# A change to a kernel

A Trainium2 kernel in raw Bass. Each change is traced through the code before it is run; then its result is given, and at the end why.

## The inputs

From the reference program:

~~~python
D_MODEL = 1024
BATCH = 1
SEQ = 1024
DEPTH = 2
GRID_W = 64
CTX_LEN = 256
EPS = 1e-6
NEG_INF = -1e30
HEAD_DIM = 64
N_Q_HEADS = (D_MODEL // 2) // HEAD_DIM
N_KV_HEADS = N_Q_HEADS // 4
Q_GROUP = N_Q_HEADS // N_KV_HEADS
WINDOW = 128
BLOCK = 128
ROPE_BASE = 10000.0
ATT_WIDTH = N_Q_HEADS * HEAD_DIM
KV_WIDTH = N_KV_HEADS * HEAD_DIM
GM_WIDTH = D_MODEL // 2
GM_GROUPS = 8
GM_GROUP_DIM = GM_WIDTH // GM_GROUPS
CHUNK = 128
Q_END = ATT_WIDTH
KV_END = Q_END + 2 * KV_WIDTH
IN_WIDTH = KV_END + 2 * GM_WIDTH
MIX_WIDTH = ATT_WIDTH + GM_WIDTH
POOL_SIZES = (2, 4, 8, 16)
POOL_GROUPS = len(POOL_SIZES)
POOL_GROUP_DIM = D_MODEL // POOL_GROUPS
D_FF_DENSE = 256 * ((8 * D_MODEL // 3 + 255) // 256)
N_EXPERTS = 8
TOP_K = 2
D_FF_EXPERT = 7 * D_MODEL // 2
N_EVEN = (DEPTH + 1) // 2
N_ODD = DEPTH // 2
kernel_name = "hybrid_window_gmlp_pool_moe_dit"
_drawn_inputs = setup_inputs
def setup_inputs(seed: int = 0) -> dict:
    key = jax.random.key(seed)
    ks = jax.random.split(key, 24)
    D = D_MODEL
    f32 = jnp.float32
    nrm = lambda k, shp, s: jax.random.normal(k, shp, f32) * s
    return {
        "x": nrm(ks[0], (BATCH, SEQ, D), 1.0),
        "c": nrm(ks[1], (BATCH, D), 1.0),
        "ctx": nrm(ks[2], (BATCH, CTX_LEN, D), 1.0),
        "c_ctx": nrm(ks[3], (D,), 1.0),
        "w_ada": nrm(ks[4], (DEPTH, D, 6 * D), D ** -0.5),
        "b_ada": nrm(ks[5], (DEPTH, 6 * D), 0.02),
        "w_in": nrm(ks[6], (N_EVEN, D, IN_WIDTH), D ** -0.5),
        "attn_sink": nrm(ks[7], (N_EVEN, N_Q_HEADS), 1.0),
        "gm_gain": 1.0 + nrm(ks[8], (N_EVEN, GM_WIDTH), 0.1),
        "gm_w_s": nrm(ks[9], (N_EVEN, GM_GROUPS, CHUNK, CHUNK), CHUNK ** -0.5),
        "gm_b_s": 1.0 + nrm(ks[10], (N_EVEN, GM_GROUPS, CHUNK), 0.1),
        "w_out": nrm(ks[11], (N_EVEN, MIX_WIDTH, D), MIX_WIDTH ** -0.5),
        "ffn_w_gate": nrm(ks[12], (N_EVEN, D, D_FF_DENSE), D ** -0.5),
        "ffn_w_up": nrm(ks[13], (N_EVEN, D, D_FF_DENSE), D ** -0.5),
        "ffn_w_down": nrm(ks[14], (N_EVEN, D_FF_DENSE, D), D_FF_DENSE ** -0.5),
        "pool_w": nrm(ks[15], (N_ODD, POOL_GROUPS, POOL_GROUP_DIM, POOL_GROUP_DIM), POOL_GROUP_DIM ** -0.5),
        "pool_scale": 1.0 + nrm(ks[16], (N_ODD, D), 0.1),
        "router_w": nrm(ks[17], (N_ODD, D, N_EXPERTS), D ** -0.5),
        "moe_w_gate": nrm(ks[18], (N_ODD, N_EXPERTS, D, D_FF_EXPERT), D ** -0.5),
        "moe_w_up": nrm(ks[19], (N_ODD, N_EXPERTS, D, D_FF_EXPERT), D ** -0.5),
        "moe_w_down": nrm(ks[20], (N_ODD, N_EXPERTS, D_FF_EXPERT, D), D_FF_EXPERT ** -0.5),
        "final_gain": 1.0 + nrm(ks[21], (D,), 0.1),
    }
def setup_inputs(seed=0):
    import zlib
    import numpy as np
    out = dict(_drawn_inputs(seed))
    spreads = {}
    factors = {'attn_sink': 31.127}
    for name, (base, spread) in spreads.items():
        noise = np.random.default_rng([zlib.crc32(name.encode()), seed]).standard_normal(out[name].shape)
        drawn = base * np.exp(spread * noise) if base else spread * noise
        out[name] = __import__('jax').numpy.asarray(drawn.astype(out[name].dtype))
    for name, factor in factors.items():
        out[name] = (out[name] * factor).astype(out[name].dtype)
    return out
~~~

## The kernel

This version passes the check below. Parts that the changes do not touch are left out, as marked.

~~~python
from contextlib import ExitStack
import numpy as np
import concourse.bass as bass
from concourse import mybir
P = 128
D = 1024
SEQ = 1024
CTX_LEN = 256
DEPTH = 2
GRID_W = 64
EPS = 1e-6
NEG_INF = -1e30
HEAD = 64
Q_HEADS = D // 2 // HEAD
# ... lines 15 to 26 left out
KD = D // P
TX = SEQ // P
TC = CTX_LEN // P
CHUNK_FF = 256
FB = CHUNK_FF // P
TOKENS = 512
TILES_PASS = TOKENS // P
# ... lines 34 to 39 left out
def constants():
# ... lines 41 to 52 left out
    for g, w in enumerate(POOL_SIZES):
        for i in range(SEQ):
            lo, hi = max(i - w // 2, 0), min(i + (w - 1 - w // 2), SEQ - 1) + 1
# ... lines 56 to 71 left out
    def sem(name):
        used.append(nc.alloc_semaphore(f"{phase}_{name}"))
        return used[-1]
    ctx.callback(clear)
    return sem
def modulation_phase(nc, mod, dram, keep):
    F, R = mybir.dt.float32, mybir.dt.float32r
    ACT, ALU = mybir.ActivationFunctionType, mybir.AluOpType
    ctx = ExitStack()
    with ctx:
        def sb(n, s, d=F):
            return ctx.enter_context(nc.sbuf_tensor(f"mod_{n}", s, d))
# ... lines 84 to 88 left out
        sem = phase_semaphores(nc, ctx, "mod")
# ... lines 90 to 106 left out
        small_ld, x_ld = sem("small_ld"), [sem(f"x_ld{i}") for i in range(3)]
# ... lines 108 to 111 left out
        turned, whole, rounded, split = sem("turned"), sem("whole"), sem("rounded"), sem("split")
# ... lines 113 to 173 left out
        def _(act):
# ... lines 175 to 184 left out
            for t in range(TX + TC):
                act.activation(x_sb[:, t, :], x_sb[:, t, :], ACT.Copy, scale=rstd[:, t:t + 1]).then_inc(normed, 1)
            act.wait_ge(col_out, CHUNKS)
            i = 0
            for first, tiles, col in GROUPS:
                w = tiles * P
                for k in range(KD):
                    act.wait_ge(turned, i + 1)
                    if i >= 2:
                        act.wait_ge(split, i - 1)
# ... lines 195 to 198 left out
                    act.activation(keep["x_hi"][:, k, first * P:first * P + w], x_full[:, i % 2, 0:w], ACT.Copy)\
                       .then_inc(rounded, 1)
                    i += 1
        @block.vector
        def _(dve):
# ... lines 204 to 231 left out
            for first, tiles, _ in GROUPS:
                for k in range(KD):
                    dve.wait_ge(rounded, i + 1)
                    here = slice(first * P, (first + tiles) * P)
                    dve.tensor_tensor(keep["x_lo"][:, k, here], x_full[:, i % 2, 0:tiles * P],
                                      keep["x_hi"][:, k, here].bitcast(F), ALU.subtract).then_inc(split, 1)
                    i += 1
def projection_phase(nc, w_in, dram, keep):
    F, R = mybir.dt.float32, mybir.dt.float32r
    ACT, ALU = mybir.ActivationFunctionType, mybir.AluOpType
    ctx = ExitStack()
    with ctx:
        def sb(n, s, d=F):
            return ctx.enter_context(nc.sbuf_tensor(f"proj_{n}", s, d))
# ... lines 246 to 250 left out
        sem = phase_semaphores(nc, ctx, "proj")
        W = 256
        raw = [sb(f"raw{i}", [P, KD, W]) for i in range(2)]
# ... lines 254 to 264 left out
        rounded, split, mm, turned, turned_out, ready, chain, squared = (
            sem(n) for n in ("rounded", "split", "mm", "turned", "turned_out", "ready", "chain", "squared"))
# ... lines 267 to 275 left out
        def _(sp):
            rows = w_in.rearrange("a (k p) f -> p (a k) f", p=P)
            for i, piece in enumerate(PIECES):
                if i >= 2:
                    sp.wait_ge(split, i - 1)
# ... lines 281 to 297 left out
        def _(pe):
# ... lines 299 to 308 left out
            for u, (i, t) in enumerate(UNITS):
                pe.wait_ge(split, i + 1)
# ... lines 311 to 324 left out
        def _(act):
            def round_piece(i):
# ... lines 327 to 329 left out
                act.activation(w_hi[i % 2][:, :, :], raw[i % 2][:, :, :], ACT.Copy).then_inc(rounded, 1)
            def copy_turned(u):
# ... lines 332 to 334 left out
                if piece[0] == "q":
                    to = keep["q_t"][:, 2 * int(piece[1]):2 * int(piece[1]) + 2, t * P:(t + 1) * P]
                    act.activation(to, turn_ps[i % 2][:, :, :], ACT.Copy, scale=float(HEAD) ** -0.5).then_inc(turned_out, 1)
                else:
                    act.activation(keep["k_t"][:, t * P:(t + 1) * P], turn_ps[i % 2][:, 0, :], ACT.Copy).then_inc(turned_out, 1)
# ... lines 340 to 359 left out
        def _(dve):
# ... lines 361 to 365 left out
            def rest(i):
                dve.wait_ge(rounded, i + 1)
                dve.tensor_tensor(w_lo[i % 2][:, :, :], raw[i % 2][:, :, :], w_hi[i % 2][:, :, :].bitcast(F), ALU.subtract)\
                   .then_inc(split, 1)
# ... lines 370 to 385 left out
            for u, (i, t) in enumerate(UNITS):
# ... lines 387 to 397 left out
                if PIECES[i] != "kv":
                    rotate(u, t, 4, to[:, :]).then_inc(ready, 1)
                    dve.wait_ge(ready, n + 1)
                    dve.sem_inc(left["dve"], 1)
# ... lines 402 to 410 left out
def attention_phase(nc, sink, w_ada, dram, keep):
    F = mybir.dt.float32
    ACT, ALU, AX = mybir.ActivationFunctionType, mybir.AluOpType, mybir.AxisListType
    ctx = ExitStack()
    with ctx:
        def sb(n, s, d=F):
            return ctx.enter_context(nc.sbuf_tensor(f"att_{n}", s, d))
# ... lines 418 to 422 left out
        sem = phase_semaphores(nc, ctx, "att")
# ... lines 424 to 453 left out
        def place(h):
            side = h // (Q_HEADS // 2)
# ... lines 456 to 481 left out
        def _(pe):
# ... lines 483 to 509 left out
            def value(g, quarter):
                n, h = STEPS[g * GROUP]
                first, last, _ = band(n)
                side = h // (Q_HEADS // 2)
                cols = slice(side * HEAD, (side + 1) * HEAD)
# ... lines 515 to 594 left out
        def _(act):
# ... lines 596 to 619 left out
            def copy_turned(s):
# ... lines 621 to 626 left out
                act.activation(prob_t[g % 2][:, 0:(last - first) // P, h, :],
                               near_t[:, 0:last - first].rearrange("p (a q) -> p a q", q=P), ACT.Copy).then_inc(near_copied, 1)
# ... lines 629 to 639 left out
def modulation_rest_phase(nc, b_ada, w_out, dram, keep):
    F = mybir.dt.float32
    ACT, ALU = mybir.ActivationFunctionType, mybir.AluOpType
    ctx = ExitStack()
    with ctx:
        def sb(n, s):
            return ctx.enter_context(nc.sbuf_tensor(f"rest_{n}", s, F))
        sem = phase_semaphores(nc, ctx, "rest")
# ... lines 648 to 657 left out
        KB = 2
        BLOCKS = KD // KB
        raw = [sb(f"raw{i}", [P, KB, D]) for i in range(2)]
        raw_ld, rounded, split = [sem(f"raw_ld{i}") for i in range(2)], sem("rounded"), sem("split")
        block = ctx.enter_context(nc.Block())
        @block.sync
        def _(sp):
# ... lines 665 to 672 left out
            for b in range(BLOCKS):
                if b >= 2:
                    sp.wait_ge(split, b - 1)
                sp.dma_start(raw[b % 2][:, :, :], blocks[:, b * KB:(b + 1) * KB, :]).then_inc(raw_ld[b % 2], 16)
# ... lines 677 to 695 left out
        def _(act):
            for b in range(BLOCKS):
                act.wait_ge(raw_ld[b % 2], 16 * (b // 2 + 1))
                act.activation(keep["w_out_hi"][:, b * KB:(b + 1) * KB, :], raw[b % 2][:, :, :], ACT.Copy).then_inc(rounded, 1)
        @block.vector
        def _(dve):
# ... lines 702 to 709 left out
            for b in range(BLOCKS):
                dve.wait_ge(rounded, b + 1)
                dve.tensor_tensor(keep["w_out_lo"][:, b * KB:(b + 1) * KB, :], raw[b % 2][:, :, :],
                                  keep["w_out_hi"][:, b * KB:(b + 1) * KB, :].bitcast(F), ALU.subtract).then_inc(split, 1)
            dve.wait_ge(col_mm, 1)
            for at, i in enumerate(columns):
                layer, vec = REST_VECTORS[i]
                cols = keep["ffn_cols"] if layer == 0 else keep["moe_cols"]
                slot, added = {3: (1, 0.0), 4: (0, 1.0), 5: (2, 0.0)}[vec]
                dve.scalar_tensor_tensor(cols[:, slot, :], col_ps[:, at, :], added, col_bias[:, at, :], ALU.add, ALU.add)
def mixer_output_phase(nc, gm, dram, keep):
    F, R = mybir.dt.float32, mybir.dt.float32r
    ACT, ALU = mybir.ActivationFunctionType, mybir.AluOpType
    ctx = ExitStack()
    with ctx:
        def sb(n, s, d=F):
            return ctx.enter_context(nc.sbuf_tensor(f"mix_{n}", s, d))
# ... lines 727 to 731 left out
        sem = phase_semaphores(nc, ctx, "mix")
# ... lines 733 to 751 left out
        ld, x_ld = sem("ld"), [sem(f"x_ld{i}") for i in range(2)]
# ... lines 753 to 765 left out
        def _(sp):
# ... lines 767 to 769 left out
            for t in range(TX):
                if t >= 2:
                    sp.wait_ge(x_ok, t - 1)
                sp.dma_start(x_in[t % 2][:, :], x_tiles[t]).then_inc(x_ld[t % 2], 16)
# ... lines 774 to 782 left out
        def _(pe):
# ... lines 784 to 803 left out
            def project(t):
# ... lines 805 to 807 left out
                for half in range(2):
                    bank = y_ps[2 * (t % 2) + half]
                    cols = slice(half * 512, (half + 1) * 512)
# ... lines 811 to 821 left out
        def _(act):
            for i in range(2):
                act.wait_ge(w_turned, i + 1)
                act.activation(w_s_t[:, 4 * i:4 * i + 4, :], turn_ps[i][:, :, :], ACT.Copy).then_inc(w_copied, 1)
# ... lines 826 to 835 left out
            def norm(t):
# ... lines 837 to 845 left out
                act.activation(x_norm[t % 2][:, :], x_new[t % 2][:, :], ACT.Copy, scale=srstd[:, t:t + 1]).then_inc(x_normed, 1)
# ... lines 847 to 852 left out
        def _(dve):
# ... lines 854 to 867 left out
            def gate(g):
                cols = slice(g * HEAD, (g + 1) * HEAD)
# ... lines 870 to 872 left out
            def rest_cat(t):
                for half in range(2):
                    dve.wait_ge(cat_rounded, 2 * t + half + 1)
                    dve.tensor_tensor(cat_lo[t % 2][:, 4 * half:4 * half + 4, :], by_feature(t, half),
                                      cat_hi[t % 2][:, 4 * half:4 * half + 4, :].bitcast(F), ALU.subtract).then_inc(cat_split, 1)
            def add(t):
                dve.wait_ge(y_mm, t + 1)
                if t:
                    dve.wait_ge(x_ok, t)
                for half in range(2):
                    x = dve.tensor_tensor(gated[:, half * 512:(half + 1) * 512], y_ps[2 * (t % 2) + half][:, :],
                                          keep["gate0"][:, half * 512:(half + 1) * 512], ALU.mult)
                x.then_inc(y_read, 1)
                dve.wait_ge(y_read, t + 1)
                dve.wait_ge(x_ld[t % 2], 16 * (t // 2 + 1))
                if t >= 2:
                    dve.wait_ge(x_st[t % 2], 32 * (t // 2))
                    dve.wait_ge(x_normed, t - 1)
                dve.tensor_tensor(x_new[t % 2][:, :], gated[:, :], x_in[t % 2][:, :], ALU.add).then_inc(x_ok, 1)
# ... lines 892 to 906 left out
def pool_phase(nc, pool_w, pool_scale, ident, dram):
    F = mybir.dt.float32
    ACT, ALU = mybir.ActivationFunctionType, mybir.AluOpType
    ctx = ExitStack()
    with ctx:
        def sb(n, s, d=F):
            return ctx.enter_context(nc.sbuf_tensor(f"pool_{n}", s, d))
# ... lines 914 to 918 left out
        sem = phase_semaphores(nc, ctx, "pool")
        G = len(POOL_SIZES)
        GD = D // G
# ... lines 922 to 971 left out
        def _(pe):
            def difference(t):
# ... lines 974 to 977 left out
                for g in range(G):
                    cols = slice(g * GD, (g + 1) * GD)
# ... lines 980 to 1016 left out
        def _(act):
# ... lines 1018 to 1037 left out
            def norm(t):
# ... lines 1039 to 1043 left out
                act.activation(x_norm[t % 2][:, :], x[:, t, :], ACT.Copy, scale=rstd[:, TX + t:TX + t + 1]).then_inc(normed, 1)
# ... lines 1045 to 1056 left out
        def _(dve):
# ... lines 1058 to 1079 left out
            for t in range(TX):
# ... lines 1081 to 1083 left out
                for half in range(2):
                    cols = slice(half * 512, (half + 1) * 512)
# ... lines 1086 to 1091 left out
def routing_phase(nc, router_w, dram, keep):
    F, I = mybir.dt.float32, mybir.dt.int32
    ACT, ALU, AX = mybir.ActivationFunctionType, mybir.AluOpType, mybir.AxisListType
    ctx = ExitStack()
    with ctx:
        def sb(n, s, d=F):
            return ctx.enter_context(nc.sbuf_tensor(f"route_{n}", s, d))
# ... lines 1099 to 1103 left out
        sem = phase_semaphores(nc, ctx, "route")
        E = N_EXPERTS
        router = sb("router", [P, KD, E])
        before = sb("before", [P, P])
        ones = sb("ones", [P, P])
        expert_of = sb("expert_of", [P, E])
# ... lines 1110 to 1118 left out
        either = sb("either", [P, TX, E])
# ... lines 1120 to 1142 left out
        x_ld = [sem(f"x_ld{g}") for g in range(2)]
# ... lines 1144 to 1149 left out
        def _(sp):
            for g in range(2):
                sp.dma_start(x[:, 4 * g:4 * g + 4, :], dram["xn"][g * TOKENS:(g + 1) * TOKENS, :].rearrange("(t p) d -> p t d", p=P))\
                  .then_inc(x_ld[g], 16)
            for to, name in ((before[:, :], "before"), (ones[:, :], "ones"), (keep["tokens"][:, :], "tokens")):
                sp.dma_start(to, dram[name]).then_inc(ld, 16)
            sp.dma_start(expert_of[:, :], dram["count_up"][0:E].partition_broadcast(P)).then_inc(ld, 16)
# ... lines 1157 to 1167 left out
        def _(pe):
# ... lines 1169 to 1176 left out
            for g in range(2):
                pe.wait_ge(x_ld[g], 16)
# ... lines 1179 to 1207 left out
        def _(dve):
# ... lines 1209 to 1233 left out
            dve.tensor_tensor(gap[:, :], best[:, :, 1], best[:, :, 0], ALU.subtract).then_inc(gap_ok, 1)
# ... lines 1235 to 1287 left out
def output_phase(nc, final_gain, dram, keep, out):
    F = mybir.dt.float32
    ACT, ALU = mybir.ActivationFunctionType, mybir.AluOpType
    ctx = ExitStack()
    with ctx:
        def sb(n, s, d=F):
            return ctx.enter_context(nc.sbuf_tensor(f"out_{n}", s, d))
        sem = phase_semaphores(nc, ctx, "out")
# ... lines 1296 to 1303 left out
        x_ld = [sem(f"x_ld{t}") for t in range(TX)]
# ... lines 1305 to 1308 left out
        def _(sp):
            sp.dma_start(gain[:, :], final_gain.partition_broadcast(P)).then_inc(ld, 16)
            for t in range(TX):
                sp.dma_start(x[:, t, :], dram["x3"][t * P:(t + 1) * P, :]).then_inc(x_ld[t], 16)
# ... lines 1313 to 1334 left out
        def _(dve):
            def add(t):
                dve.wait_ge(x_ld[t], 16)
                dve.wait_ge(y_ld[t], 16 * TOP_K)
                for i in range(TOP_K):
                    dve.scalar_tensor_tensor(x[:, t, :], y[:, t, i, :], keep["weight"][:, i, t:t + 1], x[:, t, :],
                                             ALU.mult, ALU.add).then_inc(chain if i == 0 else x_ok, 1)
                    if i == 0:
                        dve.wait_ge(chain, t + 1)
# ... lines 1344 to 1359 left out
def expert_mlp_phase(nc, name, shape, weights, columns, ident, rows_of, y_rows, table, prepare=None, gate_row=None):
    F, R = mybir.dt.float32, mybir.dt.float32r
    ACT, ALU, AX = mybir.ActivationFunctionType, mybir.AluOpType, mybir.AxisListType
    passes, C = shape
    gate_w, up_w, down_w = weights
    ctx = ExitStack()
    with ctx:
        def sb(n, s, d=F):
# ... lines 1368 to 1383 stand in the diff
        x_full = h_full
        h = [sb(f"h{i}", [P, FB, 2, TOKENS], R) for i in range(2)]
        y_t = sb("y_t", [P, KD, TOKENS])
        y_out = sb("y_out", [P, 2, D])
        g_ps = [ps(f"g{f}") for f in range(FB)]
        u_ps = [ps(f"u{f}") for f in range(FB)]
        y_ps = [ps(f"y{i}") for i in range(4)]
        x_ps = [g_ps[0], u_ps[0], g_ps[1], u_ps[1]]
        g_loaded, u_loaded, d_loaded, x_loaded, all_stored = (sem(n) for n in ("g_ld", "u_ld", "d_ld", "x_ld", "all_st"))
        y_stored = [sem(f"y_st{i}") for i in range(2)]
        g_rounded, u_rounded, d_rounded = (sem(n) for n in ("g_rnd", "u_rnd", "d_rnd"))
        g_split, u_split, d_split = (sem(n) for n in ("g_spl", "u_spl", "d_spl"))
        x_turned, x_rounded, x_whole, x_split = (sem(n) for n in ("x_t", "x_rnd", "x_wh", "x_spl"))
        g_done, u_done, silu_done, h_whole, h_rounded, h_split = (sem(n) for n in ("g_mm", "u_mm", "silu", "h_wh", "h_rnd", "h_spl"))
        halves_added, y_whole = sem("halves"), sem("y_wh")
        y_done, y_added, y_turned, y_left, y_right = (sem(n) for n in ("y_mm", "y_add", "y_t2", "y_l", "y_r"))
        gate_loaded = sem("gate_ld") if table is not None else None
        gate_all = y_t[:, 0:2, :].rearrange("p a b -> p (a b)")
        def few(width):
            return table is not None and width == P
        W0, U0, X0, H0, Y0, A0, T0, O0 = 1, 2 * FB, KD, FB, 2 * KD, 4, KD, TILES_PASS
        block = ctx.enter_context(nc.Block())
        def each_pass(eng, body):
# ... lines 1407 to 1410 left out
            with eng.Fori(0, passes) as p:
# ... lines 1412 to 1458 left out
        def parity(p, c):
            return (c if table is not None else p * C + c) % 2
        def chunk_pairs(eng, p, first, last, body):
            pairs = (last - first + 1) // 2
            with eng.Fori(0, pairs) as i:
                body(2 * i + first, parity(p, first))
                body(2 * i + first + 1, parity(p, first + 1))
            for c in range(first + 2 * pairs, last + 1):
                body(c, parity(p, c))
        @block.sync
        def _(sp):
            def pick(w, expert, lo_row, rows, lo_col, cols):
# ... lines 1471 to 1487 stand in the diff
                    return 0
# ... lines 1489 to 1512 stand in the diff
                    rows_of(pool, p, t, x_rows[:, t, :]).then_inc(x_loaded, 16)
# ... lines 1514 to 1521 stand in the diff
            each_pass(pool, one_pass)
        @block.tensor
        def _(pe):
            pe.sem_inc(u_done, U0)
            pe.sem_inc(y_done, Y0)
            def turn_rows(p, k):
                if k == 0:
                    pe.wait_ge(x_loaded, (p + 1) * TILES_PASS * 16)
# ... lines 1530 to 1545 left out
            def hidden(p, c, par, width, narrow):
# ... lines 1547 to 1549 left out
                for f in range(FB):
                    for bank, w_hi, w_lo, split, freed, done in (
                            (g_ps[f], g_hi[par], g_lo[par], g_split, silu_done, g_done),
                            (u_ps[f], u_hi[par], u_lo[par], u_split, h_whole, u_done)):
                        if f == 0:
                            pe.wait_ge(split, n + W0 + 1)
# ... lines 1556 to 1560 left out
            def down(p, c, par, width, narrow, ready_next=False):
# ... lines 1562 to 1567 left out
                pe.wait_ge(d_split, n + W0 + 1)
                pe.wait_ge(h_split, (n + 1) * FB + H0)
                for db in range(KD):
                    if ready_next and db < KD - 4:
                        turn_rows(p + 1, db + 4)
                    pe.wait_ge(y_added, n * KD + db - 3 + A0)
                    for f in range(FB):
                        wh, wl = (w[:, f, db * P:(db + 1) * P] for w in (d_hi[par], d_lo[par]))
                        last = product(y_ps[db % 4], wh, wl, h[par][:, f, :, :], width, narrow, f == 0, f == FB - 1)
                    last.then_inc(y_done, 1)
# ... lines 1578 to 1591 left out
            def hidden_few(p, c, par, first, count):
                n = p * C + c
                early = type(c) is int and c < 2
                if first == 0:
                    if early and c == 0:
                        pe.wait_ge(x_split, (p + 1) * KD + 2)
                    pe.wait_ge(g_split, n + W0 + 1)
                    pe.wait_ge(u_split, n + W0 + 1)
# ... lines 1600 to 1607 left out
                if first + count == KD:
                    last.then_inc(u_done, FB)
# ... lines 1610 to 1617 left out
            def down_few(p, c, par):
# ... lines 1619 to 1623 left out
                pe.wait_ge(d_split, n + W0 + 1)
# ... lines 1625 to 1628 left out
                for half in range(2):
                    cols = slice(half * 512, (half + 1) * 512)
                    for f in range(FB):
# ... lines 1632 to 1634 left out
                        pe.matmul(y_ps[half][:, :], hh, d_hi[par][:, f, cols], start=first and f == 0, stop=False)
                        pe.matmul(y_ps[half][:, :], hh, d_lo[par][:, f, cols], start=False, stop=False)
                        last = pe.matmul(y_ps[half][:, :], hl, d_hi[par][:, f, cols], start=False, stop=final and f == FB - 1)
                last.then_inc(y_done, KD)
            def pass_of_few(p):
                def step(c, par):
                    hidden_few(p, c, par, 0, KD // 2)
                    turn_few(p, c - 1, 1 - par)
                    hidden_few(p, c, par, KD // 2, KD // 2)
                    down_few(p, c - 1, 1 - par)
                hidden_few(p, 0, parity(p, 0), 0, KD)
                step(1, parity(p, 1))
                chunk_pairs(pe, p, 2, C - 1, step)
                turn_few(p, C - 1, parity(p, C - 1))
                down_few(p, C - 1, parity(p, C - 1))
                pe.sem_inc(y_turned, KD)
            def one_pass(p, width, narrow):
# ... lines 1652 to 1654 left out
                hidden(p, 0, parity(p, 0), width, narrow)
                def step(c, par):
                    hidden(p, c, par, width, narrow)
                    down(p, c - 1, 1 - par, width, narrow)
                chunk_pairs(pe, p, 1, C - 1, step)
                down(p, C - 1, parity(p, C - 1), width, narrow, has_next(p))
                turn_result(p, width)
            for k in range(KD):
                turn_rows(0, k)
            each_width(pe, "pe", one_pass)
        @block.scalar
        def _(act):
            act.sem_inc(silu_done, H0)
            act.sem_inc(y_left, O0)
            for i in range(2):
                act.sem_inc(y_stored[i], 16)
# ... lines 1671 to 1677 stand in the diff
            def round_u(p, c, par):
                n = p * C + c
                round_up(n, par, raw_u, u_hi, u_loaded, u_rounded, u_done, (n - 1) * FB + U0)
            def round_d(p, c, par):
                n = p * C + c
                round_up(n, par, raw_d, d_hi, d_loaded, d_rounded, y_done, (n - 1) * KD + Y0)
            def silu(p, c, f, width, narrow):
# ... lines 1685 to 1693 left out
            def round_hidden(p, c, par, f, width):
                n = p * C + c
                act.wait_ge(h_whole, n * FB + f + 1 + H0)
                act.wait_ge(y_done, (n - 1) * KD + Y0)
                act.activation(h[par][:, f, 0, 0:width], h_full[:, f, 0:width], ACT.Copy).then_inc(h_rounded, 1)
            def ready_tokens(p):
                act.wait_ge(u_done, p * C * FB + U0)
                act.wait_ge(h_split, p * C * FB + H0)
                for k in range(KD):
# ... lines 1703 to 1707 left out
                    act.activation(x[:, k, 0, :], x_full[:, k % 2, :], ACT.Copy).then_inc(x_rounded, 1)
            def silu_few(p, c, par):
                act.wait_ge(u_done, (p * C + c + 1) * FB + U0)
                act.activation(h_full[:, par, 0:CHUNK_FF], g_ps[par][:, 0:CHUNK_FF], ACT.Silu).then_inc(silu_done, FB)
            def round_few(p, c, par):
                n = p * C + c
                act.wait_ge(g_done, (n + 1) * FB)
                act.wait_ge(y_done, (n - 1) * KD + Y0)
                act.activation(h[par][:, :, 0, 0:P], u_ps[par][:, 0:CHUNK_FF].rearrange("p (f q) -> p f q", f=FB), ACT.Copy)\
                   .then_inc(h_rounded, FB)
# ... lines 1718 to 1731 stand in the diff
                act.dma_start(y_rows(p, 0), y_out[:, 0, :]).then_inc(y_stored[0], 16)
                for t in range(1, TILES_PASS):
                    act.wait_ge(y_stored[t % 2], (p * (TILES_PASS // 2) + t // 2 + 1) * 16)
                    act.sem_inc(y_stored[t % 2], 16)
            def one_pass(p, width, narrow):
                if few(width):
                    pass_of_few(p)
                    return
                if table is not None:
                    act.sem_inc(gate_loaded, 16)
                def step(c, par, round_next=True):
                    if round_next:
                        round_g(p, c + 1, 1 - par)
                    silu(p, c, 0, width, narrow)
                    if round_next:
                        round_u(p, c + 1, 1 - par)
                    round_hidden(p, c, par, 0, width)
                    silu(p, c, 1, width, narrow)
                    round_hidden(p, c, par, 1, width)
                    round_d(p, c, par)
                chunk_pairs(act, p, 0, C - 2, step)
                step(C - 1, parity(p, C - 1), has_next(p))
# ... lines 1754 to 1756 left out
                for t in range(TILES_PASS):
                    if t < tiles:
                        act.wait_ge(y_turned, p * KD + 2 * t + 1 + T0)
                        act.wait_ge(y_stored[t % 2], (p * (TILES_PASS // 2) + t // 2 + 1) * 16)
                        act.activation(y_out[:, t % 2, 0:D // 2], y_ps[2 * t % 4][:, :], ACT.Copy)\
# ... lines 1762 to 1765 left out
                    else:
                        act.wait_ge(y_stored[t % 2], (p * (TILES_PASS // 2) + t // 2 + 1) * 16)
                        act.sem_inc(y_stored[t % 2], 16)
            if table is None:
                ready_tokens(0)
            round_g(0, 0, 0)
# ... lines 1772 to 1778 left out
            act.sem_inc(all_stored, 1)
        @block.vector
        def _(dve):
            if table is not None:
                dve.memset(y_t[:, :, :], 0.0).then_inc(y_added, A0)
                dve.wait_ge(y_added, A0)
            else:
# ... lines 1786 to 1791 stand in the diff
            dve.sem_inc(y_right, O0)
# ... lines 1793 to 1803 stand in the diff
                n = p * C + c
                dve.wait_ge(g_done, n * FB + f + 1)
                dve.wait_ge(h_split, n * FB + f - FB + 1 + H0)
                add_halves(h_full[:, f, 0:width], g_ps[f], width)
            def add_up(p, c, f, width):
                dve.wait_ge(u_done, (p * C + c) * FB + f + 1 + U0)
                add_halves(h_full[:, f, TOKENS // 2:TOKENS // 2 + width], u_ps[f], width)
            def whole(p, c, f, width, narrow):
# ... lines 1812 to 1817 left out
                dve.wait_ge(u_done, n * FB + f + 1 + U0)
                dve.tensor_tensor(h_full[:, f, 0:width], h_full[:, f, 0:width], up, ALU.mult)\
                   .then_inc(h_whole, 1)
            def rest_hidden(p, c, par, f, width):
                n = p * C + c
                dve.wait_ge(h_rounded, n * FB + f + 1)
                dve.tensor_tensor(h[par][:, f, 1, 0:width], h_full[:, f, 0:width], h[par][:, f, 0, 0:width].bitcast(F),
                                  ALU.subtract).then_inc(h_split, 1)
            def add(p, c, db, cols, first=False):
                n = p * C + c
                dve.wait_ge(y_done, n * KD + db + 1 + Y0)
                gate = columns[:, 2, db:db + 1]
                if first:
                    dve.tensor_scalar(y_t[:, db, 0:cols], y_ps[db % 4][:, 0:cols], gate, None, ALU.mult)\
                       .then_inc(y_added, 1)
                else:
                    dve.wait_ge(y_added, (n - 1) * KD + db + 1 + A0)
                    dve.scalar_tensor_tensor(y_t[:, db, 0:cols], y_ps[db % 4][:, 0:cols], gate,
                                             y_t[:, db, 0:cols], ALU.mult, ALU.add).then_inc(y_added, 1)
            def split_tokens(p, k):
                dve.wait_ge(x_rounded, p * KD + k + 1)
                dve.tensor_tensor(x[:, k, 1, :], x_full[:, k % 2, :], x[:, k, 0, :].bitcast(F),
                                  ALU.subtract).then_inc(x_split, 1)
            def whole_few(p, c, par):
                n = p * C + c
                dve.wait_ge(silu_done, (n + 1) * FB + H0)
                gated = h_full[:, par, 0:CHUNK_FF]
                dve.tensor_tensor(gated, gated, g_ps[par][:, CHUNK_FF:2 * CHUNK_FF], ALU.mult).then_inc(h_whole, FB)
            def rest_few(p, c, par):
                dve.wait_ge(h_rounded, (p * C + c + 1) * FB)
                dve.tensor_tensor(h[par][:, :, 1, 0:P], u_ps[par][:, 0:CHUNK_FF].rearrange("p (f q) -> p f q", f=FB),
                                  h[par][:, :, 0, 0:P].bitcast(F), ALU.subtract).then_inc(h_split, FB)
            def pass_of_few(p):
                dve.sem_inc(halves_added, 2 * C * FB)
                def step(c, par):
# ... lines 1853 to 1858 stand in the diff
                    split_tokens(p + 1, k)
                dve.wait_ge(y_done, (p + 1) * C * KD + Y0)
                dve.wait_ge(gate_loaded, (p + 1) * 16)
                dve.wait_ge(y_stored[0], (p * (TILES_PASS // 2) + 1) * 16)
                for half in range(2):
                    cols = slice(half * 512, (half + 1) * 512)
                    last = dve.tensor_tensor(y_out[:, 0, cols], y_ps[half][:, :], gate_all[:, cols], ALU.mult)
                last.then_inc(y_right, TILES_PASS)
                dve.sem_inc(y_added, C * KD)
                dve.sem_inc(y_whole, 1)
            def one_pass(p, width, narrow):
# ... lines 1870 to 1872 left out
                cols = 2 * width if narrow else width
                if not narrow and table is not None:
                    dve.sem_inc(halves_added, 2 * C * FB)
                def step(c, par, share=2, rest_next=True):
                    if narrow:
                        add_gate(p, c, 0, width)
                    if rest_next:
                        rest_g(p, c + 1, 1 - par)
                    if narrow:
                        add_up(p, c, 0, width)
                    whole(p, c, 0, width, narrow)
                    if narrow:
                        add_gate(p, c, 1, width)
                        rest_hidden(p, c, par, 0, width)
                    if rest_next:
                        rest_u(p, c + 1, 1 - par)
                    if narrow:
                        add_up(p, c, 1, width)
                    else:
                        rest_hidden(p, c, par, 0, width)
                    whole(p, c, 1, width, narrow)
                    if share == 1:
                        dve.wait_ge(y_turned, p * KD + T0)
                    if share:
                        for db in range(2):
# ... lines 1898 to 1904 stand in the diff
                chunk_pairs(dve, p, 2, C - 2, step)
                step(C - 1, parity(p, C - 1), 2, has_next(p))
                if has_next(p):
                    split_tokens(p + 1, 0)
                    split_tokens(p + 1, 1)
                for db in range(KD):
                    if has_next(p) and db + 2 < KD:
                        split_tokens(p + 1, db + 2)
                    add(p, C - 1, db, cols)
                if narrow:
                    dve.wait_ge(y_added, (p + 1) * C * KD + A0)
                    dve.tensor_tensor(y_t[:, :, 0:width], y_t[:, :, 0:width], y_t[:, :, width:cols], ALU.add)\
                       .then_inc(y_whole, 1)
                else:
                    dve.wait_ge(y_added, (p + 1) * C * KD + A0)
                    dve.sem_inc(y_whole, 1)
# ... lines 1921 to 1935 left out
def backbone(nc, a, tables, out):
    F, R, I = mybir.dt.float32, mybir.dt.float32r, mybir.dt.int32
# ... lines 1938 to 1942 left out
    with outer:
        outer.enter_context(nc.allow_non_contiguous_dma(reason="small vectors and tables, one number to a partition"))
        def sb(stack, n, s, d=F):
            return stack.enter_context(nc.sbuf_tensor(n, s, d))
# ... lines 1947 to 1962 left out
        with left:
# ... lines 1964 to 1966 left out
            with right:
                with tokens_side:
                    for name in ("x_hi", "x_lo"):
                        keep[name] = tokens_side.enter_context(nc.sbuf_tensor(name, [P, KD, SEQ + CTX_LEN], R))
# ... lines 1971 to 2001 left out
        def slot_tile(pool, p, t, to):
            pool.tensor_copy(keep["token_now"][:, t:t + 1], keep["token_of"][:, bass.ds(p * TILES_PASS + t, 1)]).then_inc(picked, 1)
            pool.wait_ge(picked, p * TILES_PASS + t + 1)
            pool.sem_inc(gathered, 1)
# ... lines 2006 to 2029 left out
~~~

## The check

Each version is built for the chip and then run in the instruction-level simulator with its race detector on. The run must end, and the outputs must be finite and agree with the reference within bounds. A version can fail by a data race, a semaphore race, a deadlock, NaN or inf, wrong values, a read of memory that it has not written, or a refusal by the build. The simulator fills memory that was never written with NaN and refuses most reads of bytes that still belong to an earlier tile. The race detector takes semaphore waits and drains, with what follows from them, as order. Queue order serves between TensorE's matmuls and transposes, except in the row-tile case below; on another engine it does not order a compute instruction's write after an earlier compute instruction's read, whatever the distance. It also counts as data races, when nothing orders them, two engines on one PSUM bank and 32-partition quadrant, reads included; two matmuls from different row tiles of one tiling mode into one bank and quadrant; and two Pool instructions in which different Q7 cores both read or both write the same 16 partitions, the cores being counted from each operand's start partition. A wait on an engine's compute instruction covers its earlier compute instructions. Most reads of SBUF or PSUM bytes last written under another tensor's name are refused, padding included.

## Change 1, to the kernel above

~~~diff
--- before.py
+++ after.py
@@ -1368,16 +1368,17 @@
             return ctx.enter_context(nc.sbuf_tensor(f"{name}_{n}", s, d))
         def ps(n):
             return ctx.enter_context(nc.psum_tensor(f"{name}_{n}", [P, TOKENS], F))
+        def in_place(n, s):
+            raw = nc.alloc_sbuf_tensor_at(f"{name}_raw_{n}", s, F, offset=nc.sbuf_base)
+            return sb(n, s, R), raw
         sem = phase_semaphores(nc, ctx, name)
-        raw_g = sb("raw_g", [P, KD, CHUNK_FF])
-        raw_u = sb("raw_u", [P, KD, CHUNK_FF])
-        raw_d = sb("raw_d", [P, FB, D])
         gu_hi = [sb(f"gu_hi{i}", [P, KD, 2, CHUNK_FF], R) for i in range(2)]
-        gu_lo = [sb(f"gu_lo{i}", [P, KD, 2, CHUNK_FF], R) for i in range(2)]
+        gu_lo, raw_gu = zip(*(in_place(f"gu_lo{i}", [P, KD, 2, CHUNK_FF]) for i in range(2)))
         g_hi, u_hi = ([w[:, :, side, :] for w in gu_hi] for side in range(2))
         g_lo, u_lo = ([w[:, :, side, :] for w in gu_lo] for side in range(2))
+        raw_g, raw_u = ([w[:, :, side, :] for w in raw_gu] for side in range(2))
         d_hi = [sb(f"d_hi{i}", [P, FB, D], R) for i in range(2)]
-        d_lo = [sb(f"d_lo{i}", [P, FB, D], R) for i in range(2)]
+        d_lo, raw_d = zip(*(in_place(f"d_lo{i}", [P, FB, D]) for i in range(2)))
         x_rows = sb("x_rows", [P, TILES_PASS, D])
         x = sb("x", [P, KD, 2, TOKENS], R)
         h_full = sb("h_full", [P, FB, TOKENS])
@@ -1471,17 +1472,16 @@
                 if table is None:
                     return w[0, bass.ds(lo_row, rows), bass.ds(lo_col, cols)]
                 return w[bass.ds(expert, 1), bass.ds(lo_row, rows), bass.ds(lo_col, cols)].rearrange("a r c -> (a r) c")
-            def load_in(p, c, expert):
+            def load_in(p, c, par, expert):
                 n = p * C + c
-                sp.wait_ge(g_split, n + W0)
-                sp.dma_start(raw_g[:, :, :], pick(gate_w, expert, 0, D, c * CHUNK_FF, CHUNK_FF)
+                sp.wait_ge(u_done, (n - 1) * FB + U0)
+                sp.dma_start(raw_g[par][:, :, :], pick(gate_w, expert, 0, D, c * CHUNK_FF, CHUNK_FF)
                              .rearrange("(k p) f -> p k f", p=P)).then_inc(g_loaded, 16)
-                sp.wait_ge(u_split, n + W0)
-                sp.dma_start(raw_u[:, :, :], pick(up_w, expert, 0, D, c * CHUNK_FF, CHUNK_FF)
+                sp.dma_start(raw_u[par][:, :, :], pick(up_w, expert, 0, D, c * CHUNK_FF, CHUNK_FF)
                              .rearrange("(k p) f -> p k f", p=P)).then_inc(u_loaded, 16)
-            def load_down(p, c, expert):
-                sp.wait_ge(d_split, p * C + c + W0)
-                sp.dma_start(raw_d[:, :, :], pick(down_w, expert, c * CHUNK_FF, CHUNK_FF, 0, D)
+            def load_down(p, c, par, expert):
+                sp.wait_ge(y_done, (p * C + c - 1) * KD + Y0)
+                sp.dma_start(raw_d[par][:, :, :], pick(down_w, expert, c * CHUNK_FF, CHUNK_FF, 0, D)
                              .rearrange("(b p) d -> p b d", p=P)).then_inc(d_loaded, 16)
             def expert_of(p):
                 if table is None:
@@ -1489,24 +1489,20 @@
                 return sp.value_load(table[0:1, 0, bass.ds(p, 1)], min_val=0, max_val=gate_w.shape[0] - 1)
             def one_pass(p):
                 expert = expert_of(p)
-                with sp.Fori(1, C) as c:
-                    load_in(p, c, expert)
-                    load_down(p, c - 1, expert)
+                def step(c, par):
+                    load_in(p, c, par, expert)
+                    load_down(p, c - 1, 1 - par, expert)
+                chunk_pairs(sp, p, 1, C - 1, step)
                 if has_next(p):
-                    load_in(p + 1, 0, expert_of(p + 1))
-                load_down(p, C - 1, expert)
+                    load_in(p + 1, 0, parity(p + 1, 0), expert_of(p + 1))
+                load_down(p, C - 1, parity(p, C - 1), expert)
             if table is None:
                 sp.wait_ge(x_loaded, TILES_PASS * 16)
-            load_in(0, 0, expert_of(0))
+            load_in(0, 0, 0, expert_of(0))
             each_pass(sp, one_pass)
         @block.gpsimd
         def _(pool):
             pool.sem_inc(x_turned, X0)
-            def rest_d(p, c, par):
-                n = p * C + c
-                pool.wait_ge(d_rounded, n + 1)
-                pool.tensor_tensor(d_lo[par][:, :, :], raw_d[:, :, :], d_hi[par][:, :, :].bitcast(F), ALU.subtract)\
-                    .then_inc(d_split, 1)
             def fetch(p):
                 pool.wait_ge(x_turned, p * KD + X0)
                 for t in range(TILES_PASS):
@@ -1514,8 +1510,6 @@
             def one_pass(p):
                 if has_next(p):
                     fetch(p + 1)
-                chunk_pairs(pool, p, 0, C - 1, lambda c, par: rest_d(p, c, par))
-            pool.sem_inc(d_split, W0)
             if prepare:
                 prepare(pool)
             fetch(0)
@@ -1671,7 +1665,7 @@
             def round_up(n, par, raw, hi, loaded, rounded, freed, count):
                 act.wait_ge(freed, count)
                 act.wait_ge(loaded, (n + 1) * 16)
-                act.activation(hi[par][:, :, :], raw[:, :, :], ACT.Copy).then_inc(rounded, 1)
+                act.activation(hi[par][:, :, :], raw[par][:, :, :], ACT.Copy).then_inc(rounded, 1)
             def round_g(p, c, par):
                 n = p * C + c
                 round_up(n, par, raw_g, g_hi, g_loaded, g_rounded, u_done, (n - 1) * FB + U0)
@@ -1718,14 +1712,16 @@
             def pass_of_few(p):
                 act.wait_ge(y_turned, p * KD + T0)
                 act.dma_start(gate_all, gate_row.partition_broadcast(P)).then_inc(gate_loaded, 16)
-                def step(c, par):
-                    round_g(p, c + 1, 1 - par)
+                def step(c, par, round_next=True):
                     silu_few(p, c, par)
                     round_u(p, c + 1, 1 - par)
+                    round_d(p, c, par)
                     round_few(p, c, par)
-                    round_d(p, c, par)
+                    if round_next:
+                        round_g(p, c + 2, par)
+                round_g(p, 1, parity(p, 1))
                 chunk_pairs(act, p, 0, C - 2, step)
-                step(C - 1, parity(p, C - 1))
+                step(C - 1, parity(p, C - 1), False)
                 ready_tokens(p + 1)
                 act.wait_ge(y_right, (p + 1) * TILES_PASS + O0)
                 act.sem_inc(y_left, TILES_PASS)
@@ -1786,6 +1782,7 @@
                 dve.sem_inc(y_added, A0)
             dve.sem_inc(g_split, W0)
             dve.sem_inc(u_split, W0)
+            dve.sem_inc(d_split, W0)
             dve.sem_inc(h_whole, H0)
             dve.sem_inc(h_split, H0)
             dve.sem_inc(x_split, 2)
@@ -1793,11 +1790,13 @@
             dve.sem_inc(y_turned, T0)
             def rest(n, par, raw, hi, lo, rounded, split):
                 dve.wait_ge(rounded, n + 1)
-                dve.tensor_tensor(lo[par][:, :, :], raw[:, :, :], hi[par][:, :, :].bitcast(F), ALU.subtract).then_inc(split, 1)
+                dve.tensor_tensor(lo[par][:, :, :], raw[par][:, :, :], hi[par][:, :, :].bitcast(F), ALU.subtract).then_inc(split, 1)
             def rest_g(p, c, par):
                 rest(p * C + c, par, raw_g, g_hi, g_lo, g_rounded, g_split)
             def rest_u(p, c, par):
                 rest(p * C + c, par, raw_u, u_hi, u_lo, u_rounded, u_split)
+            def rest_d(p, c, par):
+                rest(p * C + c, par, raw_d, d_hi, d_lo, d_rounded, d_split)
             def add_halves(to, bank, width):
                 dve.reduce_sum(to, bank[:, 0:2 * width].rearrange("p (s w) -> p w s", s=2), AX.X).then_inc(halves_added, 1)
             def add_gate(p, c, f, width):
@@ -1853,6 +1852,7 @@
                     rest_g(p, c + 1, 1 - par)
                     whole_few(p, c, par)
                     rest_u(p, c + 1, 1 - par)
+                    rest_d(p, c, par)
                     rest_few(p, c, par)
                 chunk_pairs(dve, p, 0, C - 1, step)
                 for k in range(KD):
@@ -1898,7 +1898,11 @@
                             add(p, c - 1, db, cols, share == 1)
                     rest_hidden(p, c, par, 1, width)
                     if share:
-                        for db in range(2, KD):
+                        for db in range(2, 5):
+                            add(p, c - 1, db, cols, share == 1)
+                    rest_d(p, c, par)
+                    if share:
+                        for db in range(5, KD):
                             add(p, c - 1, db, cols, share == 1)
                 step(0, parity(p, 0), 0)
                 step(1, parity(p, 1), 1)
~~~

### Trace

1. The hunks in order, without judgement.
 - Allocation: `raw_g`, `raw_u`, `raw_d` go. `in_place` puts a float32 name at `nc.sbuf_base`, then allocates `gu_lo{i}` and `d_lo{i}`; the raw views are indexed by parity.
 - SP loads: `load_in` and `load_down` take `par` and wait on `u_done` and `y_done` instead of `g_split`, `u_split`, `d_split`. The completion semaphores `g_loaded`, `u_loaded`, `d_loaded` stay single.
 - SP loop: `Fori(1, C)` becomes `chunk_pairs`.
 - Pool: `rest_d` and its `sem_inc(d_split, W0)` go.
 - ACT: `round_up` reads `raw[par]`; the few-token `step` is reordered and rounds g two chunks ahead.
 - DVE: `sem_inc(d_split, W0)`, `rest` with `raw[par]`, and a new `rest_d` called in both step bodies.

2. Space and names. Three 8 KiB raw buffers per partition are dropped and none added, so there is no growth. `raw_gu[i]` has the shape of `gu_lo[i]` at 4 bytes an element, so element addresses coincide if the next allocation starts at `nc.sbuf_base`, as the line intends. Does any read meet bytes last written under the other name? The DMA writes the raw name, ACT and DVE read the raw name, `rest` writes the lo name, and PE reads lo after `split`. Each read follows a write under its own name. No trouble here.

3. `rest` now writes in place: `lo[par]` over `raw[par]` at equal addresses. ACT's earlier read of raw is ordered by `dve.wait_ge(rounded, n + 1)`, since `rounded` is incremented by that ACT instruction. Output and input coincide exactly, element for element. Closed.

4. Can a load overwrite low parts that PE still reads? `sp.wait_ge(u_done, (n - 1) * FB + U0)` with FB = 2, U0 = 4. For n = 0 it is 2, for n = 1 it is 4, both covered by `pe.sem_inc(u_done, U0)`. For n = 2 it is 6, reached when chunk 0's second u product completes; chunk 0 used the same parity. PE's earlier g products are covered too, since matmuls complete in program order. For n = 5 it is 12, chunk 3 done. The older DVE writes and ACT reads on that slot are ordered through split and PE. For down, `(n - 1) * KD + Y0` with KD = 8, Y0 = 16 gives 8, 16, 24 for n = 0, 1, 2; 24 is chunk 0's down finished. Buffer reuse is ordered.

5. Parity on SP. Dense C = 2816 / 256 = 11; expert C = 3584 / 256 = 14. For the dense first pass, `chunk_pairs(sp, p, 1, C - 1, step)` gives chunk 1 slot 1, chunk 2 slot 0, up to chunk 10 slot 0; `load_down(p, c - 1, 1 - par)` gives chunk 0 slot 0. The next pass starts at 11, slot 1, which `parity(p + 1, 0)` gives. For experts, 14 is even, so each pass restarts at slot 0. Indices agree with ACT and DVE.

6. Does the reordered few-token path lock up? ACT starts with `round_g(p, 1, ...)`, then at c = 0 does silu, u of 1, d of 0, `round_few`, g of 2. `round_g(2)` waits for `u_done` of chunk 0, which PE reaches without it. SP's load 2 waits for the same event, after `load_down(0)`, which waits only for 8. DVE's order g 1, whole 0, u 1, d 0, rest 0 asks for the increments in the order ACT makes them. At c = 12, `round_g(14)` is the next pass's chunk 0 on slot 0; at c = 13 it is skipped, and u of 14 follows. No cycle.

7. `rest_d` on DVE. In the dense step it follows `rest_hidden(..., 1, ...)` and five adds; ACT's `round_d(p, c, par)` follows `round_hidden(..., 1, ...)`. The wait `d_rounded >= n + 1` is met by ACT, which needs only `y_done` of chunk n-2 and the load. PE's `down` of chunk c is issued after hidden c+1. `d_split` gets its W0 = 1 from DVE now, matching the waits `n + W0 + 1`. Removing the Pool block also took away SP's wait on `d_split`, which is picked up in step 8.

8. The waits removed on SP are to be checked for their second role. Before, `sp.wait_ge(g_split, n + W0)` held load n until chunk n-1 had been split, hence rounded, hence landed: one load at a time on `g_loaded`. Now the first loads run as follows. Load 0: needs `u_done >= 2`. Load 1, the first trip of `step`: needs `u_done >= 4`. Both are satisfied by `pe.sem_inc(u_done, U0)` before any matmul. Does anything between them wait for load 0 to land? On SP there are only the two `dma_start` lines of `load_in`, no wait on `g_loaded`, and the printed start of `one_pass`. So the g DMA for slot 0 and the g DMA for slot 1 are both in flight, and each adds 16 to the same `g_loaded`.

9. ACT opens with `round_g(0, 0, 0)`, whose line is `act.wait_ge(loaded, (n + 1) * 16)`, that is `g_loaded >= 16`. With both loads outstanding, 16 can be composed of increments from either. The Trainium skill's DMA page states this case: two DMAs in flight sharing one semaphore let a wait for the earlier one pass before it has landed, and it asks for one semaphore per in-flight slot; it also says completion is not FIFO per issuing engine. Could load 1 be held until ACT has met its wait for load 0? Its only wait is on `u_done`, already at 4. So nothing closes it.

10. The same shape holds on `u_loaded`: loads 0 and 1 need no landing between them. Later, load n+1 needs hidden n-1 complete, which relies on split n-1, not on load n landing, so the pattern recurs in a middle trip. On `d_loaded`, `load_down(1)` needs 16, already there, and comes after `load_in(2)`, which waits for hidden 0; that does not imply that down load 0 landed. Elsewhere double-buffered loads use a semaphore per slot, such as `raw_ld[b % 2]` and `x_ld[t % 2]`, while this change keeps one.

11. Weighing. Buffer reuse, in-place rounding, parities and the few-token order close. What does not close is the shared load semaphore. It is reached at the first wait of the first expert-MLP phase, on every schedule, because both increments are unordered with respect to ACT's wait for 16. A stale or unwritten read of raw bytes is only its consequence. The forecast is a semaphore race at `g_loaded`.

Verdict before the run: it fails with a semaphore race (chance of passing: 8 in 100).

### Result

The version failed with a semaphore race.

~~~text
SemaphoreRace: Activation (I-8179) waits for semaphore $104 ffn_g_ld >= 16, which can be met by SP (I-6723) (incremented it to 16) and also by SP (I-6743) (incremented it to 32): on hardware the wait may pass after either.
~~~

## Trying a fix

Steps 8 to 10 found this. Semaphore $104 `ffn_g_ld` is `g_loaded`: Activation's wait for 16 is `round_g(0, 0, 0)`, and SP's I-6723 and I-6743 are loads 0 and 1. `u_loaded` and `d_loaded` share the slip; each needs a semaphore per slot.

~~~diff
--- before.py
+++ after.py
@@ -1391,5 +1391,6 @@
         y_ps = [ps(f"y{i}") for i in range(4)]
         x_ps = [g_ps[0], u_ps[0], g_ps[1], u_ps[1]]
-        g_loaded, u_loaded, d_loaded, x_loaded, all_stored = (sem(n) for n in ("g_ld", "u_ld", "d_ld", "x_ld", "all_st"))
+        g_loaded, u_loaded, d_loaded = ([sem(f"{n}{i}") for i in range(2)] for n in ("g_ld", "u_ld", "d_ld"))
+        x_loaded, all_stored = sem("x_ld"), sem("all_st")
         y_stored = [sem(f"y_st{i}") for i in range(2)]
         g_rounded, u_rounded, d_rounded = (sem(n) for n in ("g_rnd", "u_rnd", "d_rnd"))
@@ -1477,11 +1478,11 @@
                 sp.wait_ge(u_done, (n - 1) * FB + U0)
                 sp.dma_start(raw_g[par][:, :, :], pick(gate_w, expert, 0, D, c * CHUNK_FF, CHUNK_FF)
-                             .rearrange("(k p) f -> p k f", p=P)).then_inc(g_loaded, 16)
+                             .rearrange("(k p) f -> p k f", p=P)).then_inc(g_loaded[par], 16)
                 sp.dma_start(raw_u[par][:, :, :], pick(up_w, expert, 0, D, c * CHUNK_FF, CHUNK_FF)
-                             .rearrange("(k p) f -> p k f", p=P)).then_inc(u_loaded, 16)
+                             .rearrange("(k p) f -> p k f", p=P)).then_inc(u_loaded[par], 16)
             def load_down(p, c, par, expert):
                 sp.wait_ge(y_done, (p * C + c - 1) * KD + Y0)
                 sp.dma_start(raw_d[par][:, :, :], pick(down_w, expert, c * CHUNK_FF, CHUNK_FF, 0, D)
-                             .rearrange("(b p) d -> p b d", p=P)).then_inc(d_loaded, 16)
+                             .rearrange("(b p) d -> p b d", p=P)).then_inc(d_loaded[par], 16)
             def expert_of(p):
                 if table is None:
@@ -1665,5 +1666,5 @@
             def round_up(n, par, raw, hi, loaded, rounded, freed, count):
                 act.wait_ge(freed, count)
-                act.wait_ge(loaded, (n + 1) * 16)
+                act.wait_ge(loaded[par], (n - par + 2) * 8)
                 act.activation(hi[par][:, :, :], raw[par][:, :, :], ACT.Copy).then_inc(rounded, 1)
             def round_g(p, c, par):
~~~

Slot `par` equals n modulo 2 in both phases, so `(n - par + 2) * 8` gives 16, 16, 32, 32 for n = 0 to 3. Load n+2 is issued only after PE finished chunk n, hence after ACT's wait on that slot, so no increment is ambiguous. The new risks are three more semaphores per phase and a left-out line that still uses a single load semaphore. A second fault hidden behind the first cannot be excluded, but the traced orders close. Chance of passing: 86 in 100.

The patched version passed the check.

The pass confirms that one completion semaphore per slot, counted by `(n - par + 2) * 8`, removes the ambiguous waits; no left-out line needed the single ones. It does not show each of the three pairs to be needed, as they were not tried alone, and the version was not run on a chip. This cures the fault: both loads stay in flight, no order is added, and the cost is three semaphores per phase.

## Why change 1 failed

The rule is the one in the Trainium skill's DMA page: a count shared by two DMAs in flight does not tell which has landed, so where a wait counts only one of them, each in-flight slot needs its own semaphore. A wait for the total of both would be safe. Here load 1's increment is ordered neither after ACT's wait for 16 nor after load 0's increments. Before the change, `sp.wait_ge(g_split, n + W0)` and its `u_split` and `d_split` counterparts kept one load in flight per semaphore. A chip could be harmed: the DMA engines finish independently, so the count may mix parts of both loads and ACT may round stale bytes.

The trace in hindsight. The forecast of the trace was right. Steps 8 and 9 decided it: both loads pass on the initial `u_done` of 4, and the wait for 16 can be met by either. Step 9's "ACT opens with `round_g(0, 0, 0)`" and step 11's "first wait of the first expert-MLP phase" are false for the dense phase: under `if table is None:` ACT first runs `ready_tokens(0)`, which has waits of its own. Those waits do not hold SP's load 1, so the verdict is unaffected. Step 7's last sentence is also wrong: SP's wait on `d_split` went with the `load_down` hunk, not with Pool's `rest_d`, and it is step 10 that takes up the down loads. The patched version's pass also supports, for the simulator, the orders argued in steps 2 to 7: in-place names, slot reuse, parities, the few-token order and DVE's `rest_d`, none of which the patch touches. Step 2 rested on how `nc.sbuf_base` places the next allocation, which no printed line shows.

To carry over. When a change turns a single load buffer into two slots and replaces the wait that held load n until load n-1 was consumed, check whether two loads can now be in flight on one completion semaphore while a wait counts only the earlier one, starting with the waits that initial increments already meet.
